# A change to a kernel

A Trainium2 kernel in raw Bass. Each change is traced through the code before it is run; then its result is given, and at the end why.

## The inputs

From the reference program:

~~~python
D_MODEL = 1024
BATCH = 1
SEQ = 256
DEPTH = 2
HEAD_DIM = 64
MOBA_HEADS = 8
DSA_HEADS = 8
MOBA_BLOCK = 256
MOBA_TOPK = 3
MOBA_QCHUNK = 32
DSA_TOPK = 256
DSA_QBLOCK = 128
IDX_HEADS = 4
IDX_DIM = 64
REL_BUCKETS = 32
REL_MAX_DIST = 1024
MLA_HEADS = 16
MLA_Q_RANK = 384
MLA_KV_RANK = 256
MLA_NOPE = 64
MLA_ROPE = 32
MLA_V = 64
MLA_QK = MLA_NOPE + MLA_ROPE
MLA_QBLOCK = 128
ROPE_BASE = 10000.0
D_FF_DENSE = 2816
N_EXPERTS = 8
TOP_K = 2
D_FF_EXPERT = 3584
EPS = 1e-6
EVEN_IN_SIZES = [MOBA_HEADS * HEAD_DIM] * 3 + [DSA_HEADS * HEAD_DIM] * 3 + [IDX_HEADS * IDX_DIM, IDX_DIM, IDX_HEADS]
D_IN_EVEN = sum(EVEN_IN_SIZES)
ODD_IN_SIZES = [MLA_Q_RANK, MLA_KV_RANK, MLA_ROPE]
D_IN_ODD = sum(ODD_IN_SIZES)
kernel_name = "hybrid_moba_dsa_mla_moe"
_drawn_inputs = setup_inputs
def setup_inputs(seed: int = 0) -> dict:
    key = jax.random.key(seed)
    ks = iter(jax.random.split(key, 40))
    f32 = jnp.float32
    def w(shape, fan_in):
        return jax.random.normal(next(ks), shape, f32) * (fan_in ** -0.5)
    def gain(shape):
        return 1.0 + 0.1 * jax.random.normal(next(ks), shape, f32)
    NE = (DEPTH + 1) // 2
    NO = DEPTH // 2
    return {
        "x": jax.random.normal(next(ks), (BATCH, SEQ, D_MODEL), f32),
        "rel_bias": 0.5 * jax.random.normal(next(ks), (REL_BUCKETS, MOBA_HEADS + DSA_HEADS), f32),
        "mix_norm_e": gain((NE, D_MODEL)),
        "w_in_e": w((NE, D_MODEL, D_IN_EVEN), D_MODEL),
        "moba_q_norm": gain((NE, HEAD_DIM)),
        "moba_k_norm": gain((NE, HEAD_DIM)),
        "dsa_q_norm": gain((NE, HEAD_DIM)),
        "dsa_k_norm": gain((NE, HEAD_DIM)),
        "w_out_e": w((NE, (MOBA_HEADS + DSA_HEADS) * HEAD_DIM, D_MODEL), (MOBA_HEADS + DSA_HEADS) * HEAD_DIM),
        "ffn_norm_e": gain((NE, D_MODEL)),
        "w_gate_e": w((NE, D_MODEL, D_FF_DENSE), D_MODEL),
        "w_up_e": w((NE, D_MODEL, D_FF_DENSE), D_MODEL),
        "w_down_e": w((NE, D_FF_DENSE, D_MODEL), D_FF_DENSE),
        "mix_norm_o": gain((NO, D_MODEL)),
        "w_in_o": w((NO, D_MODEL, D_IN_ODD), D_MODEL),
        "q_a_norm": gain((NO, MLA_Q_RANK)),
        "kv_a_norm": gain((NO, MLA_KV_RANK)),
        "w_uq": w((NO, MLA_Q_RANK, MLA_HEADS * MLA_QK), MLA_Q_RANK),
        "w_ukv": w((NO, MLA_KV_RANK, MLA_HEADS * (MLA_NOPE + MLA_V)), MLA_KV_RANK),
        "mla_q_norm": gain((NO, MLA_QK)),
        "mla_k_norm": gain((NO, MLA_QK)),
        "w_out_o": w((NO, MLA_HEADS * MLA_V, D_MODEL), MLA_HEADS * MLA_V),
        "ffn_norm_o": gain((NO, D_MODEL)),
        "w_router": w((NO, D_MODEL, N_EXPERTS), D_MODEL),
        "b_router": 0.01 * jax.random.normal(next(ks), (NO, N_EXPERTS), f32),
        "w_gate_o": w((NO, N_EXPERTS, D_MODEL, D_FF_EXPERT), D_MODEL),
        "w_up_o": w((NO, N_EXPERTS, D_MODEL, D_FF_EXPERT), D_MODEL),
        "w_down_o": w((NO, N_EXPERTS, D_FF_EXPERT, D_MODEL), D_FF_EXPERT),
    }
def setup_inputs(seed=0):
    import zlib
    import numpy as np
    out = dict(_drawn_inputs(seed))
    spreads = {}
    factors = {}
    for name, (base, spread) in spreads.items():
        noise = np.random.default_rng([zlib.crc32(name.encode()), seed]).standard_normal(out[name].shape)
        drawn = base * np.exp(spread * noise) if base else spread * noise
        out[name] = __import__('jax').numpy.asarray(drawn.astype(out[name].dtype))
    for name, factor in factors.items():
        out[name] = (out[name] * factor).astype(out[name].dtype)
    return out
~~~

## The kernel

This version passes the check below. Parts that the changes do not touch are left out, as marked.

~~~python
import concourse.bass as bass
from concourse import mybir
from contextlib import ExitStack
P = 128
S = 256
TT = S // P
D = 1024
DC = D // P
HD = 64
NH = 16
IDXH = 4
BUCKETS = 32
FFD = 2816
QR, KVR, ROPE = 384, 256, 32
QKD = 96
NE = 8
# ... lines 17 to 26 left out
LOG = 384
# ... lines 28 to 30 left out
CW = 2048
NT = 512
G_MIX_E, G_FFN_E, G_MIX_O, G_FFN_O, G_QA, G_KVA, G_HEAD, G_MLA, G_ROWS = 0, 8, 16, 24, 32, 35, 37, 41, 43
# ... lines 34 to 40 left out
PHASES = ((False, "g"), (False, "u"), (True, "g"), (True, "u"), (False, "d"), (True, "d"))
SG, SU, DOWN, SMALL_DOWNS = 16, 24, 32, 40
E_PLACES = 11
Q = P // 4
QW = EW // 4
QB = QW // P
L_TILES, S_TILES = 3, 2
L_CAP, S_CAP = L_TILES * Q, S_TILES * Q
X_CAP = L_CAP + S_CAP
YC = D // 4
# ... lines 51 to 56 left out
GH = NH // GROUPS
def hybrid_trunk(nc, x, rel_bias, mix_norm_e, w_in_e, moba_q_norm, moba_k_norm, dsa_q_norm,
# ... lines 59 to 85 left out
    with ExitStack() as ctx:
        sems = {}
        def sem(name):
            if name not in sems:
                sems[name] = ctx.enter_context(nc.semaphore(name))
            return sems[name]
# ... lines 92 to 103 left out
        gain = sb("gain", [P, G_ROWS + 5])
# ... lines 105 to 126 left out
        xn, z = place(0, "xn", [P, TT, D])
        v0, _ = place(0, "v0", [P, TT, NH * HD])
# ... lines 129 to 133 left out
        grow, _ = place(z1 - 512, "grow", [G_ROWS, P])
        lg, z2 = place(z1, "lg", [P, 4, LOG])
        pT, _ = place(z2, "pT", [P, 2, LOG])
# ... lines 137 to 145 left out
        lg_last, _ = place(z2, "lg_last", [P, LOG])
# ... lines 147 to 153 left out
        v1, _ = place(0, "v1", [P, TT, NH * 64])
        latn, z = place(z0, "latn", [P, TT, QR + KVR])
        rot, _ = place(z0, "rot", [P, 2, TT * GH * ROPE])
# ... lines 157 to 162 left out
        route_raw, _ = place(z0 + 8 * LOG, "route_raw", [P, DC, NE])
        hi_c, _ = place(z0, "hi_c", [P, CW], f32r)
        qkT, z = place(z, "qkT", [P, NH, 2 * S])
        kpj, _ = place(z, "kpj", [P, TT * ROPE])
# ... lines 167 to 180 left out
        y_l, _ = place(z0, "y_l", [P, L_TILES, YC])
        rt, _ = place(z0, "rt", [P, 9, TT * NE * NE])
        y_s, _ = place(z, "y_s", [P, S_TILES, YC])
        gpick, _ = place(z + S_TILES * YC, "gpick", [P, TT, L_TILES + S_TILES, P])
# ... lines 185 to 187 left out
        xT, _ = place(z - DC * S, "xT", [P, DC, S])
        ffg, _ = place(z2, "ffg", [P, D])
        junk, _ = place(z2, "junk", [P, TT, NT])
        xe = nc.alloc_sbuf_tensor_at("xe", [P, DC, X_CAP], f32, offset=a_hi_at)
# ... lines 192 to 195 left out
        PS = ctx.enter_context(nc.psum_tensor("PS", [P, 8, NT], f32))
# ... lines 197 to 240 left out
        FIRST_GATHER, GATHER, GATHER_S0 = (6, 7), (2, 3, 4), 6
# ... lines 242 to 293 left out
        def _(sp):
            for c, src in enumerate(chunks):
# ... lines 296 to 305 left out
                elif c >= RAW:
# ... lines 307 to 351 left out
            def spare_chunk(i, k, e):
# ... lines 353 to 357 left out
                elif k < SPARE_DOWN:
# ... lines 359 to 385 left out
                cols = slice(g * YC, (g + 1) * YC)
                sp.wait_ge(sem("moe_add"), 8 * PAIRS - 3 + g)
                sp.dma_start(out[0].rearrange("(t p) d -> p t d", p=P)[:, :, cols], X[:, :, cols]).then_inc(sem("stored"), 16)
            sp.wait_ge(sem("stored"), 4 * 16)
        @block.scalar
        def _(act):
            nsplit = [0]
            def split(c):
                assert nsplit[0] == c
                nsplit[0] += 1
                if c == C_ROUTE or not is_split(c):
                    return
                act.wait_ge(raw_full[c % RAW], 16 * (c // RAW + 1))
                if c == C_OUTO + 2:
                    act.wait_ge(sem("at_pv"), 2 * NH)
                elif c >= C_OUTO:
                    act.wait_ge(mm_done, OUT_HI_FREE[c - C_OUTO])
                elif c >= STG:
                    act.wait_ge(mm_done, c - STG + 1)
                nc.scalar.activation(high_of(c), raw_of(c), ACT.Copy).then_inc(hi_done, 1)
# ... lines 406 to 413 stand in the diff
                        nc.scalar.activation(a_hi[:, dc, :], PS[:, 4 + c, d * S:(d + 1) * S], ACT.Copy,
                                             scale=gain[:, 8 * q + dc:8 * q + dc + 1]).then_inc(sem("norm_hi"), 1)
            def norm_squares(q, half):
                if q:
                    act.wait_ge(sem("resid"), 2 * (q - 1) + half + 1)
                else:
                    act.wait_ge(sem(f"x_in{half}"), 16)
                cols = slice(half * NT, (half + 1) * NT)
                for t in range(TT):
                    nc.scalar.activation(junk[:, t, :] if q == 3 else xn[:, t, cols], X[:, t, cols], ACT.Square,
                                         accum_out=nst[:, q, 2 * half + t:2 * half + t + 1]).then_inc(sem("norm_ss"), 1)
            def norm_root(q):
                act.wait_ge(sem("norm_ms"), q + 1)
                nc.scalar.activation(nst[:, q, 8:10], nst[:, q, 6:8], ACT.Sqrt).then_inc(sem("norm_rt"), 1)
            def spare_root(q):
                nc.scalar.activation(nst[:, q, 12:13], nst[:, q, 12:13], ACT.Sqrt)
            def pair_step(s):
                if s >= 3:
                    p = s - 3
                    act.wait_ge(sem("at_pv"), 2 * p + 2)
                    nc.scalar.activation(mix_hi[:, p, :] if p < 4 else a_hi[:, p, :], PS[:, mix_bank(p), 0:S], ACT.Copy)\
                        .then_inc(sem("at_ohi"), 1)
                if 2 <= s < NH // 2 + 2:
                    for h in (2 * s - 4, 2 * s - 3):
# ... lines 438 to 440 left out
                        nc.scalar.activation(pT[:, h % 2, :], PS[:, turned_bank_of(h), 0:LOG], ACT.Copy).then_inc(sem("at_pt"), 1)
# ... lines 442 to 448 left out
            def heads(h0, n, logits, probs_t):
                for s in range(n + 4):
                    if 3 <= s <= n + 2:
# ... lines 452 to 455 left out
                        nc.scalar.activation(probs_t[:, h % 4, :], PS[:, 6 + h % 2, 0:LOG], ACT.Copy)\
                            .then_inc(sem("at_pt"), 1)
                    if s < n:
                        h = h0 + s
                        act.wait_ge(sem("at_max"), h + 1)
                        nc.scalar.activation(logits[:, h % 4, 0:P], logits[:, h % 4, 0:P], ACT.Exp,
                                             bias=nm[:, h, 0:1], accum_out=rs[:, h, 0:1]).then_inc(sem("at_exp"), 1)
                        nc.scalar.activation(logits[:, h % 4, P:LOG], logits[:, h % 4, P:LOG], ACT.Exp,
                                             bias=nm[:, h, 1:2], accum_out=rs[:, h, 1:2]).then_inc(sem("at_exp"), 1)
                    if s >= 4 and (h0 + s - 4) % 2:
                        h = h0 + s - 4
                        act.wait_ge(sem("at_pv"), h + 1)
                        nc.scalar.activation(a_hi[:, h // 2 % 8, :], PS[:, h // 2 % 2, 0:S], ACT.Copy)\
                            .then_inc(sem("at_ohi"), 1)
                    if s == EVAC_AT:
                        group_evac(GROUPS - 2, 1)
                    if s in LAST_EVACS:
                        group_evac(GROUPS - 1, LAST_EVACS.index(s))
            act.dma_start(ident, consts[:, K_ID:K_ID + P]).then_inc(sem("id_in"), 16)
            for r0, src in ((G_MIX_E, mix_norm_e), (G_FFN_E, ffn_norm_e), (G_MIX_O, mix_norm_o),
                            (G_FFN_O, ffn_norm_o), (G_QA, q_a_norm), (G_KVA, kv_a_norm)):
                n = src.shape[1] // P
                act.dma_start(grow[r0:r0 + n, :], src[0].rearrange("(r p) -> r p", p=P))\
# ... lines 479 to 487 stand in the diff
            norm_squares(0, 1)
            norm_root(0)
            split_to(LEAD)
            def qk_evac(m):
                for half in range(2):
                    act.wait_ge(sem("qk_tr"), 2 * m + half + 1)
                    bank = turn_bank(m, half)
                    src = PS[:, bank, :].rearrange("p (d t) -> p d t", d=2)
                    if m == 0:
                        if half == 0:
                            ins = nc.scalar.activation(iqT[:, :, :], src, ACT.Copy)
                        else:
                            ins = nc.scalar.activation(ikT[:, :], PS[:, bank, 0:S], ACT.Copy)
                    else:
                        pair, is_k = (m - 1) // 2, (m - 1) % 2
                        dst = (qT0, kT0)[is_k][:, 4 * pair + 2 * half:4 * pair + 2 * half + 2, :]
                        g = G_HEAD + m - 1 if is_k else G_ROWS + m - 1
                        ins = nc.scalar.activation(dst, src, ACT.Copy, scale=gain[:, g:g + 1])
                    ins.then_inc(sem("qk_evac"), 1)
            def squares(n):
# ... lines 508 to 524 left out
            qk_evac(0)
# ... lines 526 to 528 left out
            split_to(C_IN + 8)
            squares(2)
            index_relu(2)
            index_relu(3)
            root(2)
            act.wait_ge(sem("gain_set"), 1)
            qk_evac(1)
            split_to(C_IN + 10)
            qk_evac(2)
            split_to(C_IN + 12)
            pair_exp(0)
            split_to(C_IN + 13)
            squares(4)
            pair_exp(1)
            root(4)
            split_to(C_IN + 14)
            pair_step(2)
            pair_exp(2)
            split_to(C_OUTE + 1)
            squares(5)
            qk_evac(3)
# ... lines 550 to 557 stand in the diff
            pair_step(5)
            split_to(C_OUTE + 4)
            pair_exp(5)
            pair_step(6)
            pair_exp(6)
            pair_step(7)
            pair_step(8)
            pair_exp(7)
            pair_step(9)
            pair_step(10)
            spare_root(1)
            split_to(C_FF + 1)
            norm_evac(1, 0)
            norm_squares(1, 0)
            split_to(C_FF + 2)
            norm_evac(1, 1)
            norm_squares(1, 1)
            norm_root(1)
            def ff_evac(j):
                for k in range(FB0[j], FB0[j + 1]):
                    act.wait_ge(sem("ff_tr"), k + 1)
                    nc.scalar.activation(act_hi[:, 2 * k:2 * k + 2, :],
                                         PS[:, 4 + k % 4, :].rearrange("p (d t) -> p d t", d=2), ACT.Copy)\
                        .then_inc(sem("ff_hi"), 1)
            for k in range(4 * FF_TILES + 4):
                split_to(max(nsplit[0], C_FF + k + 1))
                if k % 4 == 3 and k // 4 < FF_TILES:
# ... lines 585 to 591 left out
                    for t in range(TT):
                        ins = nc.scalar.activation(sg[:, t, 0:w], PS[:, t, 0:w], ACT.Silu, scale=nst[:, 1, 10 + t:11 + t])
# ... lines 594 to 598 left out
            norm_evac(2, 0)
            norm_squares(2, 0)
            split_to(C_LAT + 3)
            norm_evac(2, 1)
# ... lines 603 to 605 left out
            def lat_evac(ds):
                for d in ds:
                    bank, off = ((4, 0), (4, S), (5, 0), (6, 0), (6, S))[d]
                    act.wait_ge(sem("lat_tr"), bank - 3)
                    nc.scalar.activation(latT[:, d, :], PS[:, bank, off:off + S], ACT.Copy,
                                         scale=gain[:, G_QA + d:G_QA + d + 1]).then_inc(sem("lat_hi"), 1)
# ... lines 612 to 621 left out
            for t in range(TT):
                nc.scalar.activation(sq1[:, TT * QR + t * KVR:TT * QR + (t + 1) * KVR], PS[:, 2 + t, 0:KVR], ACT.Square,
                                     accum_out=st[:, 26 + t:27 + t]).then_inc(sem("lat_ss"), 1)
                nc.scalar.activation(kpj[:, t * ROPE:(t + 1) * ROPE], PS[:, 2 + t, KVR:KVR + ROPE], ACT.Square,
                                     scale=nst[:, 2, 10 + t:11 + t],
# ... lines 627 to 631 left out
            def group_evac(g, half):
                for h in range(GH * g + 2 * half, GH * g + 2 * half + 2):
                    act.wait_ge(sem("grp_tr"), h + 1)
                    for s, col in enumerate((G_ROWS + 4, G_MLA + 1)):
                        nc.scalar.activation(qkT[0:QKD, qk_row(h), s * S:(s + 1) * S], PS[0:QKD, turn_group_bank(h), s * S:(s + 1) * S],
                                             ACT.Copy, scale=gain[0:QKD, col:col + 1]).then_inc(sem("grp_ev"), 1)
            for g in range(GROUPS):
# ... lines 639 to 650 left out
                nc.scalar.activation(v1[:, :, g * GH * 64:(g + 1) * GH * 64].rearrange("p t (h n) -> p t h n", h=GH),
                                     kv[:, :, :, 64:128], ACT.Copy).then_inc(sem("v_read"), 1)
# ... lines 653 to 662 left out
            split_to(C_OUTO + 2)
            spare_root(3)
            split_to(C_MOE)
            def turned():
                act.wait_ge(lo_done, L_MOE)
                act.wait_ge(sem("norm_t"), 13)
                nc.scalar.activation(xT[:, 0:2, :], PS[:, 4, :].rearrange("p (d t) -> p d t", d=2), ACT.Copy)\
                    .then_inc(sem("xt_act"), 1)
            def turned_tile(i, t, dc, n):
                act.wait_ge(sem("norm_t"), 15 + i)
                nc.scalar.activation(xT[:, dc:dc + n, t * P:(t + 1) * P],
                                     PS[:, LAST_TURNED[i], 0:n * P].rearrange("p (d t) -> p d t", d=n), ACT.Copy)\
                    .then_inc(sem("xt_act"), 1)
            def last_squares(r, t, c0, n, dst):
                act.wait_ge(sem("resid"), r)
                nc.scalar.activation(junk[:, t, c0 - NT:c0 - NT + n], X[:, t, c0:c0 + n], ACT.Square, accum_out=dst)\
                    .then_inc(sem("norm_ss"), 1)
            def tile_root(t):
                act.wait_ge(sem("norm_ms"), 4 + t)
                nc.scalar.activation(nst[:, 3, 8 + t:9 + t], nst[:, 3, 6 + t:7 + t], ACT.Sqrt).then_inc(sem("norm_rt"), 1)
# ... lines 683 to 691 stand in the diff
                    ins = nc.scalar.activation(xe[:, dc, L_CAP:X_CAP], PS[:, GATHER_S0, dc * S_CAP:(dc + 1) * S_CAP], ACT.Copy,
                                               scale=gain[:, G_FFN_O + dc:G_FFN_O + dc + 1])
                ins.then_inc(sem("x_act"), 1)
            def gathered(p):
                for i in (0, 2):
                    act.wait_ge(sem("moe_gath"), 3 * p + i + 1)
                    a, b = GATHERED[i]
                    nc.scalar.activation(xe[:, a:b, :], PS[:, GATHER[i], 0:(b - a) * X_CAP].rearrange("p (d t) -> p d t", d=b - a),
                                         ACT.Copy).then_inc(sem("x_act"), 1)
            def large_silu(p, j):
                act.wait_ge(mm_done, C_MOE + p * PAIR_CHUNKS + 8)
                nc.scalar.activation(e_l[:, j, :], two_banks(LARGE_GATE[j]), ACT.Silu).then_inc(sem("l_silu"), 1)
            def large_turned(p, j):
                act.wait_ge(sem("l_tr"), 3 * p + j + 1)
                nc.scalar.activation(e_l[:, j, :], two_banks(LARGE_UP[j]), ACT.Copy).then_inc(sem("l_ev"), 1)
            def small_silu(p, j):
                act.wait_ge(mm_done, C_MOE + p * PAIR_CHUNKS + SU)
                nc.scalar.activation(e_s[:, j, :], two_banks(SMALL_GATE[j]), ACT.Silu).then_inc(sem("s_silu"), 1)
            def small_turned(p, j):
                act.wait_ge(sem("s_tr"), 2 * p + j + 1)
                nc.scalar.activation(e_s[:, j, :], two_banks(SMALL_UP[j]), ACT.Copy).then_inc(sem("s_ev"), 1)
            def large_result(p):
                act.wait_ge(mm_done, C_MOE + p * PAIR_CHUNKS + SMALL_DOWNS)
                for j in range(L_TILES):
                    nc.scalar.activation(y_l[:, j, :], PS[:, LARGE_DOWN[j], 0:YC], ACT.Copy).then_inc(sem("l_y"), 1)
            def small_result(p):
                act.wait_ge(mm_done, C_MOE + (p + 1) * PAIR_CHUNKS)
                nc.scalar.activation(y_s[:, 0, :], PS[:, SMALL_DOWN[0], 0:YC], ACT.Copy).then_inc(sem("s_y0"), 1)
# ... lines 720 to 734 left out
            def spare(i):
                for k in range(SPARE_CHUNKS):
                    act.wait_ge(raw_full[k % RAW], F_SPARE[k % RAW] + 16 * (k // RAW + 1) + i * (16 * SPARE_CHUNKS // RAW))
                    act.wait_ge(mm_done, M_SPARE + k - STG + 1 + i * SPARE_CHUNKS)
                    nc.scalar.activation(w_r[:, RAW + k % STG, :], raw[:, k % RAW, :], ACT.Copy).then_inc(hi_done, 1)
                    if k == 3:
                        for h in range(2):
                            act.wait_ge(sem("spare_gath"), 2 * i + h + 1)
                            nc.scalar.activation(a_hi[:, 4 * h:4 * h + 4, 0:P],
                                                 PS[:, 4 + h, :].rearrange("p (d t) -> p d t", d=4), ACT.Copy)\
# ... lines 745 to 751 left out
                    for j in units(k, ups_at, 5):
                        act.wait_ge(sem("spare_tr"), j + 1 + i * FE_TILES)
                        nc.scalar.activation(e_four(0, j),
                                             PS[:, 6 + j % 2, :].rearrange("p (d t) -> p d t", d=4), ACT.Copy)\
                            .then_inc(sem("spare_high"), 1)
                act.wait_ge(mm_done, M_SPARE + SPARE_CHUNKS + i * SPARE_CHUNKS)
                nc.scalar.activation(y_hi[:, :].rearrange("p (a n) -> p a n", a=2), PS[:, 0:2, :], ACT.Copy,
                                     scale=st[:, 90:91]).then_inc(sem("spare_yhi"), 1)
# ... lines 760 to 790 left out
        def _(dve):
# ... lines 792 to 797 left out
            def split(c):
                assert nsplit[0] == c
                nsplit[0] += 1
                if c == C_ROUTE:
                    dve.wait_ge(raw_full[c % RAW], 16 * (c // RAW + 1))
                    nc.vector.tensor_tensor(wr, route_raw[:, :, :],
                                            gain[:, G_FFN_O:G_FFN_O + DC].unsqueeze(2).to_broadcast([P, DC, NE]),
# ... lines 805 to 813 left out
            def first_gain():
                dve.wait_ge(sem("gain0_tr"), 1)
                nc.vector.tensor_copy(gain[:, 0:DC], PS[:, 0, 0:DC]).then_inc(sem("gain0_copy"), 1)
            def gains():
                dve.wait_ge(sem("gain_tr"), 1)
                nc.vector.tensor_copy(gain[:, DC:G_ROWS], PS[:, 2, DC:G_ROWS]).then_inc(sem("gain_copy"), 1)
                dve.wait_ge(sem("gain_copy"), 1)
                nc.vector.tensor_scalar(gain[:, G_ROWS:G_ROWS + 4], gain[:, G_HEAD:G_HEAD + 4], HD ** -0.5, None, ALU.mult)\
                    .then_inc(sem("gain_set"), 1)
                dve.wait_ge(sem("gain_set"), 1)
                step(nc.vector.memset(gain[64:P, G_MLA:G_MLA + 2], 1.0))
                step(nc.vector.tensor_scalar(gain[:, G_ROWS + 4:G_ROWS + 5], gain[:, G_MLA:G_MLA + 1], QKD ** -0.5, None, ALU.mult))
            def norm_split(q, half):
                for c in (2 * half, 2 * half + 1):
                    dve.wait_ge(sem("norm_hi"), 8 * q + 2 * c + 2)
                    for d in range(2):
                        dc = 2 * c + d
                        nc.vector.scalar_tensor_tensor(out=a_lo[:, dc, :], in0=PS[:, 4 + c, d * S:(d + 1) * S],
                                                       scalar=gain[:, 8 * q + dc:8 * q + dc + 1],
# ... lines 833 to 884 left out
            def heads(h0, n, logits, bias):
                for s in range(n + 5):
# ... lines 887 to 903 left out
                            for t, (a, b) in enumerate(((0, P), (P, LOG))):
                                out, top = logits[:, h % 4, a:b], nm[:, h, 2 + t:3 + t]
                                ins = nc.vector.tensor_tensor_reduce(out, out, dmask[:, a:b], 1.0, TAKEN, ALU.add, ALU.max, top)
                            step(ins)
                        nc.vector.tensor_scalar(nm[:, h, 0:2], nm[:, h, 2:4], -1.0, None, ALU.mult).then_inc(sem("at_max"), 1)
                    if 1 <= s <= n:
                        h = h0 + s - 1
                        dve.wait_ge(sem("at_exp"), 2 * h + 2)
                        nc.vector.reciprocal(rs[:, h, 2:4], rs[:, h, 0:2]).then_inc(sem("at_rcp"), 1)
                        dve.wait_ge(sem("at_rcp"), h + 1)
                        nc.vector.tensor_scalar(logits[:, h % 4, 0:P], logits[:, h % 4, 0:P], rs[:, h, 2:3], None, ALU.mult)\
                            .then_inc(sem("at_norm0"), 1)
                    if s >= 5 and (h0 + s - 5) % 2:
                        h = h0 + s - 5
                        dve.wait_ge(sem("at_ohi"), h // 2 + 1)
                        nc.vector.tensor_tensor(a_lo[:, h // 2 % 8, :], PS[:, h // 2 % 2, 0:S], a_hi[:, h // 2 % 8, :],
                                                ALU.subtract).then_inc(sem("at_olo"), 1)
                    if s == TURN_DVE[0]:
                        group_queries(GROUPS - 1)
                    if s == TURN_DVE[1]:
# ... lines 924 to 929 stand in the diff
            norm_split(0, 0)
            split_to(1)
            norm_split(0, 1)
            split_to(2)
            gains()
            norm_scale(0)
            split_to(LEAD)
            def top_rounds(r0, r1):
                for r in range(r0, r1):
                    nc.vector.max(top8[:, 0:8], score[:, 0:P])
                    step(nc.vector.max(top8[:, 8:16], score[:, P:LOG]))
                    nc.vector.match_replace(score[:, 0:P], top8[:, 0:8], score[:, 0:P], TAKEN)
                    step(nc.vector.match_replace(score[:, P:LOG], top8[:, 8:16], score[:, P:LOG], TAKEN))
            def pair_of(n):
                return PS[:, 2 * (n % 2):2 * (n % 2) + 2, :]
            def index_tile():
                dve.wait_ge(mm_done, C_IN + 2)
                pair = pair_of(0)
                nc.vector.tensor_tensor(idxn[:, :, 0:320], pair[:, :, 0:320], token_scale(0, [P, TT, 320]), ALU.mult)
                nc.vector.tensor_tensor(idxn[:, :, 320:384], pair[:, :, 256:320], token_scale(0, [P, TT, HD]), ALU.mult)
# ... lines 950 to 1189 left out
            def gained():
                dve.wait_ge(sem("ffg_in"), 16)
                nc.vector.tensor_tensor(xn[:, :, :], X[:, :, :], ffg[:, :].unsqueeze(1).to_broadcast([P, TT, D]),
# ... lines 1193 to 1218 left out
            nc.vector.scalar_tensor_tensor(out=nst[:, 3, 14:15], in0=st[:, 3:4], scalar=1.0 / D, in1=nst[:, 3, 5:6],
                                           op0=ALU.mult, op1=ALU.add).then_inc(sem("part_ms"), 1)
            dve.wait_ge(sem("bias8_in"), 16)
            R = lambda k: rt[:, k, 0:TT * NE].rearrange("p (t e) -> p t e", t=TT)
            F = lambda k: rt[:, k, :].rearrange("p (t e f) -> p t e f", t=TT, e=NE)
            wide = [P, TT, NE, NE]
            def tile_choice(t):
                step(nc.vector.scalar_tensor_tensor(out=R(0)[:, t, :], in0=PS[:, ROUTE_BANK + t, 0:NE], scalar=nst[:, 3, 10 + t:11 + t],
                                                    in1=gate_bias[:, :], op0=ALU.mult, op1=ALU.add))
                step(nc.vector.tensor_tensor(R(1)[:, t, :], R(0)[:, t, :], R(0)[:, t, 0:1].to_broadcast([P, NE]), ALU.is_gt))
                step(nc.vector.tensor_reduce(st[:, 4 + t:5 + t], R(1)[:, t, :], AX.X, ALU.add))
                nc.vector.tensor_scalar(st[:, t:t + 1], st[:, 4 + t:5 + t], 1.5, None, ALU.is_lt).then_inc(sem("sel0_set"), 1)
            def first_picks(t):
                dve.wait_ge(sem("sel0_set"), t + 1)
                dve.wait_ge(sem("place0_mm"), t + 1)
                step(nc.vector.scalar_tensor_tensor(out=st[:, 4 + t:5 + t], in0=PS[:, PLACE_BANK, t:t + 1], scalar=1.0, in1=st[:, t:t + 1],
                                                    op0=ALU.add, op1=ALU.mult))
                nc.vector.tensor_scalar(xpick[:, t, 0:L_CAP], iota[:, 1:L_CAP + 1], st[:, 4 + t:5 + t],
                                        nst[:, 3, 10 + t:11 + t], ALU.is_equal, ALU.mult).then_inc(sem("moe_pick"), 1)
            dve.wait_ge(sem("quarter_mm"), 3)
            tile_choice(0)
# ... lines 1240 to 1246 stand in the diff
            nc.vector.tensor_copy(xT[:, 6:8, P:S], PS[:, LAST_TURNED[2], 0:S].rearrange("p (d t) -> p d t", d=2))\
                .then_inc(sem("xt_dve"), 1)
            tile_scale(1)
            dve.wait_ge(mm_done, C_ROUTE + 1)
            tile_choice(1)
            first_picks(1)
            other, own = R(0).unsqueeze(2).to_broadcast(wide), R(0).unsqueeze(3).to_broadcast(wide)
            low = cst[:, K_LOW:K_LOW + NE * NE].rearrange("p (e f) -> p e f", e=NE).unsqueeze(1).to_broadcast(wide)
            nc.vector.tensor_tensor(F(1), other, own, ALU.is_gt)
            nc.vector.tensor_reduce(st[:, 40:42], R(0), AX.X, ALU.max)
            step(nc.vector.tensor_tensor(F(2), other, own, ALU.is_equal))
            nc.vector.tensor_tensor(R(3), R(0), st[:, 40:42].unsqueeze(2).to_broadcast([P, TT, NE]), ALU.subtract)\
                .then_inc(sem("top_sub"), 1)
            step(nc.vector.tensor_tensor(F(2), F(2), low, ALU.mult))
            step(nc.vector.tensor_tensor(F(1), F(1), F(2), ALU.add))
            step(nc.vector.tensor_reduce(R(5), F(1), AX.X, ALU.add))
            nc.vector.tensor_scalar(R(6), R(5), 1.5, None, ALU.is_lt).then_inc(sem("sel_set"), 1)
            dve.wait_ge(sem("sel_set"), 1)
            FAR = 1000.0
            row = lambda n: rt[:, 8, n * NE:(n + 1) * NE]
            grid = lambda k: (rt[:, k, :] if k < 9 else rt_last)[:, 0:NE * NE].rearrange("p (a e) -> p a e", a=NE)
            def by_size():
# ... lines 1269 to 1291 left out
                nc.vector.tensor_scalar(over[:, 0:PAIRS], row(3)[0:1, 0:PAIRS], -float(L_CAP), None, ALU.add)
                nc.vector.tensor_scalar(over[:, PAIRS:NE], row(3)[0:1, PAIRS:NE], -float(S_CAP), None, ALU.add)
                step(nc.vector.tensor_scalar(over[:, NE:SPARES], row(3)[0:1, 0:PAIRS], -float(L_CAP + P), None, ALU.add))
# ... lines 1295 to 1298 left out
                nc.vector.tensor_scalar(pos[:, :, NE:NE + PAIRS], R(3)[:, :, 0:PAIRS], -FAR - L_CAP, None, ALU.add)
                nc.vector.tensor_scalar(pos[:, :, NE + PAIRS:2 * NE], R(3)[:, :, PAIRS:NE], -FAR - S_CAP, None, ALU.add)
                step(nc.vector.tensor_scalar(pos[:, :, 2 * NE:NE + SPARES], R(3)[:, :, 0:PAIRS], -FAR - L_CAP - P, None, ALU.add))
# ... lines 1302 to 1317 left out
            def gather_picks(p, large, small):
                for t in range(TT):
                    if large:
                        ins = nc.vector.tensor_scalar(xpick[:, t, 0:L_CAP], iota[:, 0:L_CAP], pos[:, t, p:p + 1],
                                                      nst[:, 3, 10 + t:11 + t], ALU.is_equal, ALU.mult)
                    if small:
                        ins = nc.vector.tensor_scalar(xpick[:, t, L_CAP:X_CAP], iota[:, 0:S_CAP], pos[:, t, p + PAIRS:p + PAIRS + 1],
# ... lines 1325 to 1341 left out
            def gathered_first():
                dve.wait_ge(sem("moe_gath"), 2)
                nc.vector.tensor_tensor(xe[:, 4:8, 0:L_CAP], PS[:, FIRST_GATHER[1], 0:4 * L_CAP].rearrange("p (d t) -> p d t", d=4),
                                        gain[:, G_FFN_O + 4:G_FFN_O + DC].unsqueeze(2).to_broadcast([P, 4, L_CAP]), ALU.mult)\
                    .then_inc(sem("x_dve"), 1)
            def gathered(p):
                dve.wait_ge(sem("moe_gath"), 3 * p + 2)
                a, b = GATHERED[1]
                nc.vector.tensor_copy(xe[:, a:b, :], PS[:, GATHER[1], 0:(b - a) * X_CAP].rearrange("p (d t) -> p d t", d=b - a))\
# ... lines 1351 to 1438 left out
            dve.wait_ge(sem("count_mm"), 1)
# ... lines 1440 to 1466 left out
        def _(pool):
# ... lines 1468 to 1494 left out
        def _(pe):
# ... lines 1496 to 1590 left out
            def heads(h0, n, q_of, k_of, v_of, probs_t):
                for s in range(n + 4):
# ... lines 1593 to 1611 left out
                        ins.then_inc(sem("at_tr"), 1)
                    if s >= 5 and s % 2:
                        h = h0 + s - 4
                        pe.wait_ge(sem("at_pt"), h + 1)
                        pe.wait_ge(sem("at_olo"), h // 2 - 1)
                        if s == 5:
                            pe.wait_ge(sem("item_read"), 2 * GROUPS - 1)
                        dst = [PS[64 * r:64 * r + 64, h // 2 % 2, 0:S] for r in range(2)]
                        for r in range(2):
                            nc.tensor.matmul(dst[r], v_of(h - 1 + r, 0), probs_t[:, (h - 1 + r) % 4, 0:S], start=True, stop=False)
                        for r in range(2):
                            nc.tensor.matmul(dst[r][:, P:S], v_of(h - 1 + r, 1), probs_t[:, (h - 1 + r) % 4, S:LOG],
                                             start=False, stop=True).then_inc(sem("at_pv"), 1)
                    if s == TURN_AT:
                        turn_group(GROUPS - 2, 1)
                    if s == LAST_TURNS[0]:
                        pe.wait_ge(sem("item_read"), 2 * GROUPS)
                        pe.wait_ge(sem("v_read"), GROUPS)
                    if s in LAST_TURNS:
                        turn_group(GROUPS - 1, LAST_TURNS.index(s))
                    if s == n:
# ... lines 1633 to 1642 stand in the diff
                nc.tensor.transpose(PS[:, 2, 0:G_ROWS], grow[:, :], cst[0:G_ROWS, K_ID:K_ID + G_ROWS])\
                    .then_inc(sem("gain_tr"), 1)
            def turn_heads(m):
                if m == 2:
                    pe.wait_ge(sem("idx_relu"), IDXH)
                    pe.wait_ge(sem("qk_evac"), 2)
                for half in range(2):
                    bank = turn_bank(m, half)
                    for d in range(2 if (m or half == 0) else 1):
                        for t in range(TT):
                            f = (2 * half + d) * P
                            src = qn[:, m % 2, t, f:f + P] if m else idxn[:, t, f:f + P]
                            ins = nc.tensor.transpose(PS[:, bank, d * S + t * P:d * S + (t + 1) * P], src, ident)
                    ins.then_inc(sem("qk_tr"), 1)
            def turn_after(n):
                if IN_TURN[n] is not None:
                    pe.wait_ge(sem("tile_read"), n + 1)
                    turn_heads(IN_TURN[n])
            def tile(n, kh, amid=None):
                if kh == 0:
                    if n >= 2:
                        pe.wait_ge(sem("tile_read"), n - 1)
                    elif n == 0:
                        pe.wait_ge(sem("gain0_copy"), 1)
                    elif n == 1:
                        pe.wait_ge(sem("gain_copy"), 1)
                    if n == 6:
                        pe.wait_ge(sem("qk_evac"), 8)
# ... lines 1671 to 1689 left out
            pe.wait_ge(sem("qk_evac"), 2)
# ... lines 1691 to 1701 left out
            pe.wait_ge(sem("qk_evac"), 6)
# ... lines 1703 to 1711 left out
            pe.wait_ge(sem("qk_evac"), 10)
# ... lines 1713 to 1773 left out
            for q in range(FFD // 256):
                pe.wait_ge(sem("ff_lo"), q + 1)
                def body(hi, lo, low_ready):
                    for half in range(2):
# ... lines 1778 to 1787 left out
                        elif q == FFD // 256 - 1:
# ... lines 1789 to 1896 left out
            def gather_first(t, dcs):
                pe.wait_ge(sem("moe_pick"), t + 1)
                for dc in dcs:
                    ins = nc.tensor.matmul(PS[:, FIRST_GATHER[dc // 4], dc % 4 * L_CAP:(dc % 4 + 1) * L_CAP], X[:, t, dc * P:(dc + 1) * P],
                                           xpick[:, t, 0:L_CAP], start=t == 0 and dc % 4 == 0, stop=t == 1 and dc % 4 == 3)
# ... lines 1902 to 1909 left out
                nc.tensor.matmul(PS[:, 6, 0:TT * NE], ones, rt[:, 6, 0:TT * NE], start=True, stop=True).then_inc(sem("count_mm"), 1)
# ... lines 1911 to 1944 left out
            def spare_gather(i):
                pe.wait_ge(sem("spare_pick"), i + 1)
                for h in range(2):
                    for d in range(4):
                        dc = 4 * h + d
                        for t in range(TT):
                            ins = nc.tensor.matmul(PS[:, 4 + h, d * P:(d + 1) * P], xn[:, t, dc * P:(dc + 1) * P],
                                                   pick[:, t, :], start=t == 0, stop=t == 1)
                    ins.then_inc(sem("spare_gath"), 1)
            def gather_small():
                pe.wait_ge(sem("moe_pick"), 3)
                for dc in range(DC):
                    for t in range(TT):
                        ins = nc.tensor.matmul(PS[:, GATHER_S0, dc * S_CAP:(dc + 1) * S_CAP], X[:, t, dc * P:(dc + 1) * P],
                                               xpick[:, t, L_CAP:X_CAP], start=t == 0, stop=t == 1)
                ins.then_inc(sem("moe_gath"), 1)
            def gather(p):
# ... lines 1962 to 1964 left out
                for i, (a, b) in enumerate(GATHERED):
                    for dc in range(a, b):
                        for t in range(TT):
                            ins = nc.tensor.matmul(PS[:, GATHER[i], (dc - a) * X_CAP:(dc - a + 1) * X_CAP],
                                                   xn[:, t, dc * P:(dc + 1) * P], xpick[:, t, :], start=t == 0, stop=t == 1)
# ... lines 1970 to 1973 left out
                    for t in range(TT):
                        ins = nc.tensor.transpose(PS[:, bank, off + t * P:off + (t + 1) * P], gpick[:, t, j, :], ident)
                ins.then_inc(sem("moe_turn"), 1)
            def bring_back(of, y, tiles, banks):
                for t in range(TT):
                    for j in range(tiles):
                        for g in range(4):
                            rows_g = slice(g * Q, (g + 1) * Q)
                            ins = nc.tensor.matmul(PS[:, banks[g], t * YC:(t + 1) * YC], of[rows_g, j, t * P:(t + 1) * P],
                                                   y[rows_g, j, :], start=j == 0, stop=j == tiles - 1)
                            if t == TT - 1 and j == tiles - 1:
                                ins.then_inc(sem("moe_sc"), 1)
            def back_large(p):
                pe.wait_ge(sem("l_y"), L_TILES * (p + 1))
                bring_back(back_l, y_l, L_TILES, BACK_L)
            def back_small(p, banks):
                pe.wait_ge(sem("s_y0"), p + 1)
                pe.wait_ge(sem("s_y1"), p + 1)
                bring_back(back_s, y_s, S_TILES, banks)
            def two_rows(block, f):
# ... lines 1994 to 2000 stand in the diff
                elif k == 0 and j == 1:
                    if p:
# ... lines 2003 to 2008 stand in the diff
                    else:
                        pe.wait_ge(sem("x_act"), 2)
                elif k == 8:
                    pe.wait_ge(sem("l_silu"), 3 * p + j)
                elif k == SG and j == 0:
                    pe.wait_ge(sem("l_silu"), 3 * p + 3)
                elif k == SG:
                    pe.wait_ge(sem("l_ev"), 3 * p + 1)
                elif k == SU:
                    pe.wait_ge(sem("l_ev"), 3 * p + 2 + j)
                    pe.wait_ge(sem("moe_back"), 3 * p + 2 + j)
                elif k == DOWN and j == 0:
                    pe.wait_ge(sem("s_silu"), 2 * p + 2)
                elif k == SMALL_DOWNS and j == 0:
                    pe.wait_ge(sem("s_ev"), 2 * p + 2)
            def tile_products(p, k, j):
                small, kind = PHASES[k // 8]
                at = k % 8
                w = place_of(p * PAIR_CHUNKS + k)
                tile_waits(p, k, j)
                x0 = (L_CAP if small else 0) + j * Q
                bank = {"g": (LARGE_GATE, SMALL_GATE), "u": (LARGE_UP, SMALL_UP)}[kind][small][j]
                for c0, c in ((0, NT), (NT, QW - NT)):
                    for g in range(4):
                        ins = nc.tensor.matmul(PS[g * Q:(g + 1) * Q, bank + c0 // NT, 0:c], xe[:, at, x0:x0 + Q],
# ... lines 2034 to 2044 left out
            def down(p, k):
                small, _ = PHASES[k // 8]
# ... lines 2047 to 2053 left out
                        pe.wait_ge(sem("last_full"), 16)
                    for j in range(S_TILES if small else L_TILES):
                        bank = (SMALL_DOWN if small else LARGE_DOWN)[j]
                        for g in range(4):
                            ins = nc.tensor.matmul(PS[g * Q:(g + 1) * Q, bank, 0:YC],
                                                   acts[:, j, kk * P + G * Q:kk * P + (G + 1) * Q], down_columns(n - half, kk, g),
                                                   start=G == 0 and kk == 0, stop=G == 3 and kk == QB - 1)
                ins.then_inc(mm_done, 1)
            def turn(e, j, bank):
                for kk in range(QB):
                    ins = nc.tensor.transpose(PS[:, bank + kk // 4, kk % 4 * P:(kk % 4 + 1) * P],
                                              e[:, j, :].rearrange("p (r k) -> p k r", k=QB)[:, kk, :], ident)
                return ins
            def turn_large(p, j):
                pe.wait_ge(sem("l_mul"), 3 * p + j + 1)
                turn(e_l, j, LARGE_UP[j]).then_inc(sem("l_tr"), 1)
            def turn_small(p, j):
                pe.wait_ge(sem("s_mul"), 2 * p + j + 1)
                turn(e_s, j, SMALL_UP[j]).then_inc(sem("s_tr"), 1)
            def pair(p, follow):
                n = p * PAIR_CHUNKS
                for k in range(SG):
                    gate_up(p, k)
                    if p == 0 and k == 0:
                        all_places()
                    if p == 0 and k == 2:
                        gather_small()
                pe.wait_ge(*landed(n + SG))
                tile_products(p, SG, 0)
                turn_large(p, 0)
                pe.wait_ge(*landed(n + SG + 1))
                tile_products(p, SG + 1, 0)
                for k in (SG, SG + 1):
                    tile_products(p, k, 1).then_inc(mm_done, 1)
                turn_large(p, 1)
                gate_up(p, SG + 2)
                turn_large(p, 2)
                gate_up(p, SG + 3)
                gate_up(p, SG + 4)
                pe.wait_ge(sem("l_ev"), 3 * p + 3)
                if p:
                    back_small(p - 1, BACK_S)
                gate_up(p, SG + 5)
                gate_up(p, SG + 6)
                if p:
                    pe.wait_ge(sem("moe_add"), 8 * p)
                turn_picks(p)
                gate_up(p, SG + 7)
# ... lines 2102 to 2113 left out
                if follow:
                    pe.wait_ge(sem("x_act"), 2 * p + 4)
# ... lines 2116 to 2122 left out
            def spare_body(k, w, low):
# ... lines 2124 to 2129 left out
                elif k < SPARE_DOWN:
# ... lines 2131 to 2213 left out
    half = ROPE // 2
# ... lines 2215 to 2245 left out
~~~

## The check

Each version is built for the chip and then run in the instruction-level simulator with its race detector on. The run must end, and the outputs must be finite and agree with the reference within bounds. A version can fail by a data race, a semaphore race, a deadlock, NaN or inf, wrong values, a read of memory that it has not written, or a refusal by the build. The simulator fills memory that was never written with NaN and refuses most reads of bytes that still belong to an earlier tile.

## Change 1, to the kernel above

~~~diff
--- before.py
+++ after.py
@@ -406,8 +406,8 @@
             def split_to(c):
                 while nsplit[0] < c:
                     split(nsplit[0])
-            def norm_evac(q, half):
-                for c in (2 * half, 2 * half + 1):
+            def norm_evac(q, half, blocks=(0, 1)):
+                for c in (2 * half + i for i in blocks):
                     act.wait_ge(sem("norm_t"), 4 * q + c + 1)
                     for d in range(2):
                         dc = 2 * c + d
@@ -479,9 +479,10 @@
                     .then_inc(sem("gains_in") if r0 else sem("gain0_in"), 16)
             act.wait_ge(sem("spare_set"), 1)
             spare_root(0)
+            act.wait_ge(sem("gain0_copy"), 1)
+            norm_evac(0, 0, (0,))
             split_to(1)
-            act.wait_ge(sem("gain0_copy"), 1)
-            norm_evac(0, 0)
+            norm_evac(0, 0, (1,))
             split_to(2)
             norm_evac(0, 1)
             norm_squares(0, 0)
@@ -550,8 +551,8 @@
             pair_step(3)
             root(5)
             pair_exp(3)
+            qk_evac(4)
             split_to(C_OUTE + 2)
-            qk_evac(4)
             pair_step(4)
             split_to(C_OUTE + 3)
             pair_exp(4)
@@ -683,9 +684,9 @@
             def gathered_first():
                 act.wait_ge(sem("moe_gath"), 1)
                 for dc in range(4):
-                    ins = nc.scalar.activation(xe[:, dc, 0:L_CAP], PS[:, FIRST_GATHER[0], dc * L_CAP:(dc + 1) * L_CAP], ACT.Copy,
-                                               scale=gain[:, G_FFN_O + dc:G_FFN_O + dc + 1])
-                ins.then_inc(sem("x_act"), 1)
+                    nc.scalar.activation(xe[:, dc, 0:L_CAP], PS[:, FIRST_GATHER[0], dc * L_CAP:(dc + 1) * L_CAP], ACT.Copy,
+                                         scale=gain[:, G_FFN_O + dc:G_FFN_O + dc + 1])\
+                        .then_inc(sem("x_first" if dc < 3 else "x_act"), 1)
             def gathered_small():
                 act.wait_ge(sem("moe_gath"), 3)
                 for dc in range(DC):
@@ -924,6 +925,7 @@
                         group_keys(GROUPS - 1)
                     if s == TURN_DVE[2]:
                         group_rotary(GROUPS - 1, sq1)
+            nc.vector.memset(xn[:, 0, 0:S], 0.0).then_inc(sem("part_ms"), 1)
             nc.vector.memset(bias_in[BUCKETS:BUCKETS + 1, LOG:LOG + 16], 1.0).then_inc(sem("ones_set"), 1)
             nc.vector.memset(nst[:, :, 12:13], 1.0).then_inc(sem("spare_set"), 1)
             first_gain()
@@ -1240,7 +1242,7 @@
             dve.wait_ge(mm_done, C_OUTO + 4)
             last_residual(1, NT + NQ, NQ, LAST_HALVES[1])
             first_picks(0)
-            dve.wait_ge(sem("part_ms"), 1)
+            dve.wait_ge(sem("part_ms"), 2)
             dve.wait_ge(sem("norm_ss"), 17)
             tile_mean(1, nst[:, 3, 14:15])
             dve.wait_ge(sem("norm_t"), 17)
@@ -1633,10 +1635,16 @@
                         out_first(0, (0, 1))
                     if s == n + 2:
                         out_first(1, (0,))
+            def idle_products(n):
+                for _ in range(n):
+                    nc.tensor.matmul(PS[:, 7, 0:S], xn[:, 0, 0:P], xn[:, 0, 0:S], start=True, stop=True)
+            pe.wait_ge(sem("part_ms"), 1)
+            idle_products(4)
             pe.wait_ge(sem("id_in"), 16)
             pe.wait_ge(sem("gain0_in"), 16)
             nc.tensor.transpose(PS[:, 0, 0:DC], grow[0:DC, :], cst[0:DC, K_ID:K_ID + DC]).then_inc(sem("gain0_tr"), 1)
             norm_turn(0, 0)
+            idle_products(2)
             def turn_gains():
                 pe.wait_ge(sem("gains_in"), 16 * N_GAINS)
                 pe.wait_ge(sem("rows_in"), 16 * (2 + 4))
@@ -1994,7 +2002,10 @@
                 return block.rearrange("p (q r k) -> p q k r", r=P, k=2)[:, f // 2, f % 2, :]
             def tile_waits(p, k, j):
                 if k == 0 and j == 0:
-                    pe.wait_ge(sem("x_act"), 2 * p + 2 if p else 1)
+                    if p:
+                        pe.wait_ge(sem("x_act"), 2 * p + 2)
+                    else:
+                        pe.wait_ge(sem("x_first"), 1)
                     if p:
                         pe.wait_ge(sem("x_dve"), p + 1)
                         pe.wait_ge(sem("moe_add"), 8 * p - 4)
@@ -2003,6 +2014,8 @@
                         pe.wait_ge(sem("s_y1"), p)
                     else:
                         pe.wait_ge(sem("x_dve"), 1)
+                elif k == 1 and j == 0 and p == 0:
+                    pe.wait_ge(sem("x_act"), 1)
                 elif k == 8 and j == 0:
                     if p:
                         pe.wait_ge(sem("s_y0"), p)
~~~

### Trace

1. The diff by hunk.
- `norm_evac` gains `blocks`; the default `(0, 1)` keeps the old loop.
- ACT start: `gain0_copy` wait and block 0 of `norm_evac(0, 0)` now precede `split_to(1)` (bank 4, `a_hi`, `norm_hi`, `hi_done`).
- ACT: `qk_evac(4)` moves ahead of `split_to(C_OUTE + 2)` (`qk_tr`, `qk_evac`, `hi_done`).
- ACT `gathered_first`: four reads of bank 6; dc 0, 1, 2 increment the new `x_first`, dc 3 increments `x_act`.
- DVE: new memset of `xn[:, 0, 0:S]`, increment of `part_ms`; the later wait goes from 1 to 2.
- PE: new `idle_products`, 4 and then 2 matmuls, reading `xn`, writing bank 7 columns 0:256.
- PE `tile_waits`: for p = 0, k = 0, j = 0 waits `x_first` >= 1; k = 1, j = 0 waits `x_act` >= 1.

2. `norm_evac(0, half, ...)`: half 0 gives c = 0 for `(0,)` and c = 1 for `(1,)`, then half 1 gives c = 2, 3. The `norm_t` thresholds 1, 2, 3, 4 and the `norm_hi` order 1..8 are unchanged. Can block 0 before split 0 form a cycle? It needs `gain0_copy` (DVE `first_gain`, from PE's `gain0_tr`) and `norm_t` 1. PE issues `norm_turn(0, 0)` straight after the gain transpose, before any input-projection product. DVE runs `norm_split(0, 0)` before its own `split_to(1)`; it needs `norm_hi` 4, which ACT gives after split 0. Split 0 waits only for `raw_full` at its first use. No printed line forms a cycle.

3. `qk_evac(4)` waits for `qk_tr` 9 and 10, made by `turn_heads(4)` on PE. Could that need the ACT split of C_OUTE + 1? The transposes read `qn`, built from input-projection tiles, whose chunks lie before C_OUTE and are already split by `split_to(C_OUTE + 1)`. A DVE split of C_OUTE + 1 ahead of that `qn` would block it, and DVE's order here is in left-out lines. The printed lines show no cycle.

4. The memset is the first printed DVE body instruction; PE waits `part_ms` >= 1 before the first idle matmul, which reads columns 0:128 as weights and 0:256 as moving data. All 256 columns are written as zero, so there is no unwritten read. `xn` comes from `place` with no dtype, unlike `hi_c`, which passes f32r. Output is 128 x 256 fp32, 1 KiB in one 2 KiB bank, which is legal.

5. Who next writes those `xn` bytes? ACT's `norm_squares(0, 0)` writes `xn[:, t, 0:512]`. Before it ACT passes `norm_evac(0, 1)`, which waits `norm_t` 3 and 4. Those come from PE transposes of half 1, after the `idle_products(2)` that follows `norm_turn(0, 0)`. The Trainium skill's TensorE page says matmuls complete in program order, so `norm_t` 4 also covers the idle reads, and through `part_ms` the memset. `grow` starts at z1 - 512, beyond the 2048 words of `xn` if the placement is as named; its exact offset is left out.

6. Bank 7: the first reader in this phase is `norm_evac` with c = 3 (`PS[:, 4 + 3, ...]`), after `norm_t` 4, when PE has overwritten the idle zeros. Each idle matmul has start=True, so no sum is carried. The half-0 evacuation reads banks 4 and 5 while the two idle products write 7.

7. `part_ms`: the memset gives 1, the `scalar_tensor_tensor` writing `nst[:, 3, 14:15]` gives 2. DVE waits 2 before `tile_mean(1, ...)`. Both increments sit on DVE in order, and PE's wait of 1 is met by the memset alone, since the second comes far behind work that needs PE. The count closes.

8. `x_first`: ACT increments to 1, 2, 3 in order, then `x_act` to 1. For k = 0, `at` = 0, and `tile_products` reads `xe[:, 0, ...]`: value 1 covers dc 0. For k = 1, `x_act` >= 1 covers dc 1, 2, 3 by ACT's FIFO. k = 4..7 read DVE's half, covered by `x_dve` >= 1 at k = 0, j = 1. The later `x_act` values (2 for the small gather, 2p + 2) are unchanged. The data operands of the products are safe.

9. What else did the old `x_act` >= 1 at k = 0 protect? It also told PE that all four ACT reads of bank 6 (`FIRST_GATHER[0]` = 6) had ended. L_CAP = 3 * 32 = 96, so dc 0 reads columns 0:96, dc 1 96:192, dc 2 192:288, dc 3 288:384. In `pair(0)`, PE issues `gate_up(p, 0)`, then `all_places()`, then k = 1 and k = 2, then `gather_small()`. The bank-6 write of `gather_small` follows the k = 1 wait, so that one is covered.

10. Does anything touch bank 6 between k = 0 and k = 1? A printed line is `nc.tensor.matmul(PS[:, 6, 0:TT * NE], ones, rt[:, 6, 0:TT * NE], ...).then_inc(sem("count_mm"), 1)`, writing columns 0:16. Its enclosing header is left out. It stands right after `gather_first`, reads R(6) set just before `sel_set`, and writes where the first gather lives; before the gather was drained it would destroy dc 0. The fitting call site is `all_places()`, which in the old code followed the full drain.

11. Order now: PE passes `x_first` >= 1, then `x_dve` >= 1 for j = 1. DVE's `gathered_first` waits only `moe_gath` 2 and reads bank 7, so it says nothing about ACT's dc 1..3. `sel_set` comes from DVE work on `rt`, whose printed waits (`place0_mm`, `norm_t`, `mm_done` among them) do not include `x_act`. So the count matmul can write bank 6 while ACT still reads columns 96:384 of it. The bytes 0:16 themselves are ordered behind dc 0 by `x_first`; the overlap is one of bank and quadrants.

12. The Trainium skill's PSUM page says two engines on one bank and quadrant at once collide even at disjoint columns, and that the guard must be by bank. The 24 or so products of k = 0 make actual overlap unlikely, but they are no semaphore. A left-out wait inside `all_places` could close this; no printed line does.

13. Weighing: the idle products, the split order and the counts close on printed lines. The `qk_evac(4)` move rests partly on unseen DVE order. The open finding is bank 6: the drain wait moved past `all_places`, leaving ACT's dc 1..3 reads unordered against PE's count matmul. A check by bytes alone would let it through; one by bank should report it. The forecast is a PSUM bank race.

Verdict before the run: it fails with a data race (chance of passing: 44 in 100).

### Result

The version failed with a data race.

~~~text
PsumBankConflict: PSUM bank conflict (core 0): PE WRITE(PS) and the earlier Activation READ(PS) both use PSUM bank 6, partitions 0-31, and nothing orders them: the earlier instruction is Activation instruction #344 and engine PE is only synchronized with Activation instructions through #341.
Prior Instruction I-2077 : ACT Activation out=[dt.float32@xe_108_set+480:[[1280, 128], [1, 96]]] in=[dt.float32@PS_set+3360:[[4096, 128], [1, 96]], 0, dt.float32@gain_set+27:[[48, 128], [1, 1]], 0] func=ActivationFunctionType.Copy  update:S[x_act]++1
Current Instruction I-6718 :  PE Matmult out=[dt.float32@PS_set+3072:[[4096, 128], [1, 16]]] in=[dt.float32@rt_99_set+768:[[1152, 128], [1, 16]], dt.float32@cst_set+384:[[1024, 128], [1, 128]]] start_tensor_calc=True stop_tensor_calc=True tile_size=(128, 128) tile_position=(0, 0)  update:S[count_mm]++1
~~~

## Trying a fix

Steps 10 to 12 found this fault. The PE write at offset 3072, 16 wide, is the `count_mm` matmul; Activation #344 at 3360, which updates `x_act`, is dc 3. PE knows only #341, dc 0, through `x_first`. The matmul needs `x_act` >= 1 before it.

~~~diff
--- before.py
+++ after.py
@@ -1916,4 +1916,5 @@
                 nc.tensor.matmul(PS[:, 7, 2 * NE:3 * NE], ones, sel[0], start=True, stop=False)
                 nc.tensor.matmul(PS[:, 7, 2 * NE:3 * NE], tri, sel[1], start=False, stop=True).then_inc(sem("place_mm"), 1)
+                pe.wait_ge(sem("x_act"), 1)
                 nc.tensor.matmul(PS[:, 6, 0:TT * NE], ones, rt[:, 6, 0:TT * NE], start=True, stop=True).then_inc(sem("count_mm"), 1)
             out_part(C_OUTO + 2, 0, 0, NT, LAST_TILE)
~~~

The wait puts all four ACT reads of bank 6 before the count write, while the k = 0 products keep their early start. `gathered_first` reaches dc 3 after `moe_gath` 1 alone, already issued, so no cycle appears. The second `x_act` increment needs `gather_small`, later on PE. The remaining risk is a fault in left-out lines that the first stop hid; the counts of `part_ms` and `x_first` close on printed lines. Chance of passing: 90 in 100.

The patched version passed the check.

The run confirms that `x_act` >= 1 before the count matmul closes the bank conflict and that no second fault was hidden; the version was not run on a chip. It cures the fault and keeps the start of k = 0 on `x_first`. It gives up only the count matmul's chance to run beside the reads for dc 1 to 3. The later wait at k = 1 is now redundant. A wait before `all_places()` in `pair` is another place.

## Why change 1 failed

Before the change, `pe.wait_ge(sem("x_act"), 2 * p + 2 if p else 1)` ahead of the first product ended all four ACT reads of bank 6 before the count matmul.

The bytes are disjoint, but the deciding rule, in the message and the Trainium skill's PSUM page, is by bank and quadrant. On a chip an overlap in time would raise `PSUM_COLLISION` and could corrupt the reads; whether the k = 0 products always hide it is not run.

The trace in hindsight. The forecast was right. Steps 9 to 12 decided it: the old wait's second duty, the count matmul in bank 6, and the rule by bank. The message puts the count matmul after the `x_first` wait and before the `x_act` wait, which in the printed `pair` fits the call site in `all_places()` that step 10 inferred, and it settles step 12's doubt about a hidden wait. Step 3 stayed open on unseen DVE order; the patched version keeps that move and passes. It also keeps the shared `part_ms` with its values 1 and 2, so the pass bears out step 7. Step 5 leaves the `grow` offset unseen.

To carry over. When a wait is weakened to cover only the first of several PSUM reads, check every access, read or write, that another engine makes to that bank before the full wait, by bank and quadrant rather than by columns.
